# A change to a kernel

A Trainium2 kernel in raw Bass. Each change is traced through the code before it is run; then its result is given, and at the end why.

## The inputs

From the reference program:

~~~python
D_MODEL = 1024
BATCH = 1
SEQ = 512
DEPTH = 1
CTX_LEN = 256
GRID_W = 64
A_HEADS = 4
A_DK = 128
A_DV = 128
A_KW = A_HEADS * A_DK
A_VW = A_HEADS * A_DV
A_CHUNK = 64
B_WIDTH = 512
HYENA_ORDER = 2
HYENA_SHORT = 3
HYENA_EMB = 33
HYENA_BANDS = (HYENA_EMB - 1) // 2
HYENA_FFN = 64
HYENA_FAST_DECAY = 0.3
HYENA_SLOW_DECAY = 1.5
HYENA_TARGET = 1e-2
HYENA_SHIFT = 0.05
HYENA_L1_EPS = 1e-6
D_FF = 2816
N_MOD = 9
RMS_EPS = 1e-6
COL_V = 0
COL_FFW = COL_V + A_VW
COL_FBW = COL_FFW + A_KW
COL_Q = COL_FBW + A_KW
COL_G = COL_Q + A_KW
COL_HY = COL_G + A_VW
COL_MERGE = COL_HY + 3 * B_WIDTH
IN_COLS = COL_MERGE + 2 * D_MODEL
DEPTH_2 = 2
D_MIX = D_MODEL
HEAD_DIM = 64
CONV_CH = D_MIX // 4
CONV_K = 3
ATT_HEADS = D_MIX // 2 // HEAD_DIM
ATT_KV_HEADS = 2
ATT_GROUP = ATT_HEADS // ATT_KV_HEADS
WINDOW = 128
BLOCK = 128
GLA_HEADS = D_MIX // 4 // HEAD_DIM
GLA_DK = HEAD_DIM
GLA_DV = HEAD_DIM
GLA_RANK = 16
GLA_NORMALIZER = 16.0
GLA_CHUNK = 32
N_MOD_2 = 6
ROPE_BASE = 10000.0
def setup_inputs(seed=0):
    out = dict(first_inputs(seed))
    for name, value in second_inputs(seed + 1).items():
        if name != "x":
            out[name + "_2"] = value
    return out
def setup_inputs(seed=0):
    import zlib
    import numpy as np
    out = dict(_drawn_inputs(seed))
    spreads = {}
    factors = {'ctx': 8.0,
     'c_ctx': 8.0,
     'mod_b': 2.809,
     'hgrn_lb_logits': 8.0,
     'hyena_conv_b': 6.863,
     'hyena_freq1': 5.181,
     'hyena_freq2': 7.065,
     'b_mod_2': 2.707,
     'norm1_g_2': 3.669,
     'norm2_g_2': 18.112,
     'attn_sink_2': 64.0,
     'gla_gate_b_2': 5.022,
     'gla_norm_g_2': 37.866,
     'final_norm_g_2': 21.373}
    for name, (base, spread) in spreads.items():
        noise = np.random.default_rng([zlib.crc32(name.encode()), seed]).standard_normal(out[name].shape)
        drawn = base * np.exp(spread * noise) if base else spread * noise
        out[name] = __import__('jax').numpy.asarray(drawn.astype(out[name].dtype))
    for name, factor in factors.items():
        out[name] = (out[name] * factor).astype(out[name].dtype)
    return out
~~~

## The kernel

This version passes the check below. Parts that the changes do not touch are left out, as marked.

~~~python
from contextlib import ExitStack
from contextlib import contextmanager
import numpy as np
import concourse.bass as bass
from concourse import mybir
ALU = mybir.AluOpType
ACT = mybir.ActivationFunctionType
AX = mybir.AxisListType
F32 = mybir.dt.float32
F32R = mybir.dt.float32r
U8 = mybir.dt.uint8
I32 = mybir.dt.int32
P = 128
D = 1024
KC = D // P
NX = 512
NCTX = 256
NT = NX + NCTX
CH = P
XCH = NX // CH
ALLCH = NT // CH
F_THIRDS = (8, 8, 6)
DFF = sum(F_THIRDS) * P
EPS = 1e-6
# ... lines 25 to 28 left out
HD = 64
# ... lines 30 to 35 left out
VEC_AT = {}
# ... lines 37 to 41 left out
class Tally:
# ... lines 43 to 45 left out
    def now(self, name, more=0, share=1):
        base = self.n.get(name, 0) // share + more
        per = self.per.get(name, 0) // share
        return self.i * per + base if self.i is not None and per else base
    def passed(self, name, count=1):
        self.n[name] = self.n.get(name, 0) + count
    def next(self, name, count=1):
        self.passed(name, count)
        return self.now(name)
    @contextmanager
    def turns(self, i, turns, **per):
        before = dict(self.n)
# ... lines 58 to 65 left out
    def take(self, kind):
        self.passed(kind)
        return (self.n[kind] - 1) % 2
    def place(self, kind, back=0):
        return (self.n.get(kind, 0) - back) % 2
    def free(self, kind, back=0):
        return self.read(kind, back, 1)
    def read(self, kind, back=1, more=2):
        base = (self.n.get(kind, 0) - back) // 2 + more
        per = self.per.get(kind, 0) // 2
        return self.i * per + base if self.i is not None and per else base
def memory_map():
# ... lines 78 to 81 left out
        at[name] = top
        top += (words + 7) // 8 * 8
# ... lines 84 to 90 stand in the diff
        put(name, words)
    at["arena"] = top
    return at
def build(nc, ins, out, stop=None):
# ... lines 95 to 97 left out
    with ExitStack() as ctx:
# ... lines 99 to 101 left out
        def fixed(name, shape, dt=F32, parts=P):
            return at(name, shape, A[name], dt, parts)
        def arena(name, shape, words, dt=F32, parts=P):
            n = int(np.prod(shape)) if dt != U8 else int(np.prod(shape)) // 4
            assert words + n <= arena_words, (name, words, n, arena_words)
            return at(name, shape, A["arena"] + words, dt, parts)
        ident, ones, blk, rot = (fixed(n, [P]) for n in ("ident", "ones", "blk", "rot"))
        reset = fixed("reset", [NT])
        masks = fixed("masks", [2, 8, P], U8)
        amask = fixed("amask", [3 * P])
        vecs = fixed("vecs", [NVEC])
        mods = fixed("mods", [72, 2])
        cs = fixed("cs", [KC, 2])
        c4 = fixed("c4", [KC, 4], F32R)
        scv = fixed("scv", [KC, 2])
        hgv = fixed("hgv", [KC, 2])
        lb = fixed("lb", [4, 8])
# ... lines 119 to 124 stand in the diff
        wr_lo = fixed("wr_lo", [RING, D], F32R)
        H = fixed("H", [KC, NT])
        xx = (fixed("xx_hi", [KC, NX], F32R), fixed("xx_lo", [KC, NX], F32R))
        xc = (fixed("xc_hi", [KC, NCTX], F32R), fixed("xc_lo", [KC, NCTX], F32R))
# ... lines 129 to 132 left out
        xt = arena("xt", [2, NT], 16 * NT)
        rstd = arena("rstd", [NT], 18 * NT)
        sq = arena("sq", [2, NT], 16384)
        ssq = arena("ssq", [NT], 16384 + 2 * NT)
# ... lines 137 to 152 left out
        oab = (arena("oab_hi", [8, NX], 0, F32R), arena("oab_lo", [8, NX], 4096, F32R))
# ... lines 154 to 160 left out
        def unit_space(tag, w, toks, nsub):
            r = {}
            for name, shape in (("lf", [NT]), ("cum", [NT]), ("eq", [NT]), ("ek", [NT]), ("ktok", [NT]),
# ... lines 164 to 174 left out
        vtok1 = arena("vtok1", [ALLCH, 512], 8192)
# ... lines 176 to 182 stand in the diff
        mo = (arena("mo_hi", [8, NT], 0, F32R), arena("mo_lo", [8, NT], 8 * NT, F32R))
# ... lines 184 to 188 left out
        vtok2 = arena("vtok2", [ALLCH, 256], 12288)
        oacc2 = arena("oacc2", [2, NT], 13824)
        gg = arena("gg", [2, NT], 15360)
# ... lines 192 to 198 stand in the diff
        aq = arena("aq", [4, NT], 12288)
        akx = arena("akx", [NT], 12288 + 4 * NT)
        avt = arena("avt", [ALLCH, P], 12288 + 5 * NT)
# ... lines 202 to 210 left out
        def mslot(s):
            return ps[:, 2 + s, :]
        kdram = nc.dram_tensor("hyena_k", [18, P, 512], F32, kind="Internal").ap()
        n_tiles = ins["stream"].shape[0] if stop in (None, 9) else max(4, 4 + sum((72, 68, 64, 116, 28, 116, 28, 68, 0)[:stop]))
        def vec(name, i=0, n=1):
            a, _ = VEC_AT[name]
            return vecs[:, a + i:a + i + n]
        def semaphore(name):
            return ctx.enter_context(nc.semaphore(name))
        tile_hi = semaphore("tile_hi")
        tile_lo = semaphore("tile_lo")
        tile_used = semaphore("tile_used")
        misc_done = semaphore("misc_done")
        dve_step = semaphore("dve_step")
        act_step = semaphore("act_step")
# ... lines 226 to 233 left out
        root_ready = semaphore("root_ready")
# ... lines 235 to 248 left out
        decay_in = semaphore("decay_in")
        decay_ready = semaphore("decay_ready")
        ke_ready = semaphore("ke_ready")
        ex_in = semaphore("ex_in")
# ... lines 253 to 260 stand in the diff
        k_landed = semaphore("k_landed")
# ... lines 262 to 287 left out
        final_ready = semaphore("final_ready")
# ... lines 289 to 292 left out
        misc_free = [semaphore(f"misc_free{s}") for s in range(2)]
        k_stored = [semaphore(f"k_stored{s}") for s in range(4)]
        def tile_slot(tally):
            return tally.n.get("tile_used", 0) % RING
        def pe_tile(pe, tally, groups, order=None):
            s = tile_slot(tally)
            pe.wait_ge(tile_lo, tally.now("tile_used", 1))
# ... lines 300 to 313 left out
            tally.passed("tile_used")
# ... lines 315 to 317 left out
                pe.wait_ge(tile_lo, tally.now("tile_used", 1))
# ... lines 319 to 328 left out
                tally.passed("tile_used")
# ... lines 330 to 340 left out
        def pe_x_tiles(pe, tally, count, with_ctx, order=None):
# ... lines 342 to 344 left out
            ahead = tally.n["tile_used"] - 1 + RING
# ... lines 346 to 350 left out
                want = tally.i * (16 * tally.per["tile_used"] // RING) + want
            act.wait_ge(tile_used, tally.now("tile_used"))
# ... lines 353 to 355 left out
        def act_proj(act, tally, dst, n, func=ACT.Copy, done=None):
            tally.passed("tile_used")
            slot = tally.take("group")
            act.wait_ge(tile_used, tally.now("tile_used"))
# ... lines 360 to 369 left out
        def skip_tiles(tally, tiles, groups=None):
            tally.passed("tile_used", tiles)
# ... lines 372 to 378 left out
            pe.wait_ge(tile_lo, tally.now("tile_used", 1))
# ... lines 380 to 386 left out
            tally.passed("tile_used")
        def pe_mod_columns(pe, tally, row, back=1):
# ... lines 389 to 406 left out
                tally.passed("tile_used")
                split_tile(act, tally)
        def dve_mod_input(dve, tally):
            dve.wait_ge(c_hi, tally.next("c_hi"))
            dve.tensor_tensor(c4[:, :, 1:4:2], cs[:, :, :], c4[:, :, 0:4:2], ALU.subtract).then_inc(c_ready, 1)
# ... lines 412 to 414 left out
            dve.wait_ge(tile_used, tally.now("tile_used"))
            dve.tensor_copy(row[0:4, :], mslot(ms)[0:4, 0:512]).then_inc(misc_free[ms], 1)
            dve.wait_ge(misc_free[ms], tally.read("misc_done"))
        def dve_mod_columns(dve, tally, bias, m):
            ms = tally.take("misc_done")
            dve.wait_ge(misc_done, tally.now("misc_done"))
            dve.tensor_tensor(mods[:, bass.ds(m, 4), :], mslot(ms)[:, 0:8].rearrange("p (j v) -> p j v", v=2),
# ... lines 422 to 427 stand in the diff
            act.activation(sq[:, place:place + 1, 0:n], H[:, bass.ds(m, 1), 0:n], ACT.Square).then_inc(sq_ready, 1)
            act.wait_ge(sq_ready, tally.next("sq_ready"))
        def dve_sum_start(dve, tally):
            for half in range(2):
                dve.memset(ssq[:, half * NT // 2:(half + 1) * NT // 2], 0.0).then_inc(ssq_step, 1)
                dve.wait_ge(ssq_step, tally.next("ssq_step"))
        def dve_sum(dve, tally, place, n):
# ... lines 435 to 441 stand in the diff
                act.wait_ge(slot_free[tally.place("group", 2)], tally.read("group", 2))
                for m in range(KC):
                    act.wait_ge(ssq_step, tally.next("ssq_step"))
# ... lines 445 to 475 stand in the diff
                dve.tensor_scalar(scv[:, :, :], mods[:, 8 * scale:8 * scale + 8, :], 1.0, None, ALU.add
                    ).then_inc(dve_step, 1)
                dve.wait_ge(dve_step, tally.next("dve_step"))
                if gain is not None:
                    dve.tensor_tensor(scv[:, :, :], scv[:, :, :],
                                              gain.unsqueeze(2).broadcast_to([P, KC, 2]), ALU.mult
                                                  ).then_inc(dve_step, 1)
                    dve.wait_ge(dve_step, tally.next("dve_step"))
            if not summed:
# ... lines 485 to 526 stand in the diff
            if with_mod:
                pe.wait_ge(c_ready, tally.now("c_ready"))
# ... lines 529 to 552 left out
        def act_ffn(act, tally, with_ctx, with_mod=False, last=False):
# ... lines 554 to 561 left out
                        tally.passed("tile_used")
                        slot = tally.take("group")
                        act.wait_ge(slot_free[tally.place("group", 4)], tally.read("group", 4))
                        act.wait_ge(tile_used, tally.now("tile_used"))
# ... lines 566 to 569 left out
                        tally.passed("tile_used")
# ... lines 571 to 595 left out
        def dve_ffn(dve, tally, with_ctx, gate, factor, mod_bias=None):
# ... lines 597 to 606 left out
                        tally.passed("tile_used", int(mod))
                        skip_tiles(tally, 1)
                        tally.passed("tile_used", int(mod))
                        if mod and q == 1:
                            dve_mod_rows(dve, tally, rows[1])
                        tally.passed("tile_used")
                        slot = tally.take("group")
                        dve.wait_ge(slot_free[tally.place("group", 2)], tally.read("group", 2))
                        dve.wait_ge(tile_used, tally.now("tile_used"))
# ... lines 616 to 631 left out
                        tally.passed("tile_used", int(mod))
                        if mod and q == 3:
                            dve_mod_rows(dve, tally, rows[1])
                        tally.passed("tile_used")
                        slot = tally.take("group")
                        dve.wait_ge(tile_used, tally.now("tile_used"))
# ... lines 638 to 642 left out
        def dve_residual(dve, tally, slot, m, with_ctx):
            for v, (a, b) in enumerate(((0, NX), (NX, NT))[:2 if with_ctx else 1]):
                ins = dve.scalar_tensor_tensor(out=H[:, bass.ds(m, 1), a:b], in0=gslot(slot)[:, a:b].unsqueeze(1),
# ... lines 646 to 651 left out
        def chunks(ap):
            return ap.rearrange("p (c t) -> p c t", t=CH)
        def unit(space, u, per_direction):
            two = (space["eq"], space["lf"]), (space["ek"], space["ktok"])
            U = dict(space)
# ... lines 657 to 730 left out
        def act_decays(act, tally, U, scale):
            end = 0 if U["bw"] else CH - 1
# ... lines 733 to 760 left out
        def dve_cum(dve, tally, U):
            bw = U["bw"]
            cum, lf = U["cum"][:, :], U["lf"][:, :]
# ... lines 764 to 783 stand in the diff
            cum = halves(U["cum"][:, 0:toks], b)
            n = toks // (2 * b)
            a = cum[:, :, 1, 0:1] if U["bw"] else cum[:, :, 0, b - 1:b]
            a = a.broadcast_to([P, n, b])
            first, second = cum[:, :, 0, :], cum[:, :, 1, :]
            if U["bw"]:
                upper, lower = (first, a), (a, second)
            else:
                upper, lower = (a, first), (second, a)
            dve.tensor_tensor(x[:, :, 0, :], *upper, ALU.subtract).then_inc(ex_in, 1)
            dve.tensor_tensor(x[:, :, 1, :], *lower, ALU.subtract).then_inc(ex_in, 1)
# ... lines 795 to 798 left out
            dve.tensor_tensor(U["ek"][:, :], U["ek"][:, :], k[:, :], ALU.mult).then_inc(ke_ready, 1)
# ... lines 800 to 802 left out
        def dve_unit(dve, tally, U, q, k, nsub, toks, oacc, ahead, head):
# ... lines 804 to 827 left out
                dve.tensor_tensor(chunks(U["P"][:, j, 0:toks]), chunks(mslot(ms)[:, 0:toks]),
                                            ident[:, :].unsqueeze(1).broadcast_to([P, nch, CH]), ALU.mult
                                                ).then_inc(misc_free[ms], 1)
# ... lines 831 to 835 left out
            add = mslot(ms)
            for n_, c in enumerate(order[:5]):
# ... lines 838 to 845 left out
                else:
                    ins = dve.scalar_tensor_tensor(out=dst, in0=U["S"][:, n_, :], scalar=U["dec"][:, c:c + 1], in1=src,
# ... lines 848 to 868 left out
            if not bw:
                ins = dve.tensor_copy(oacc, mslot(ms)[:, 0:toks])
            else:
# ... lines 872 to 920 stand in the diff
            pe.wait_ge(misc_free[place], tally.free("misc_done"))
# ... lines 922 to 929 left out
            pe.wait_ge(misc_free[place], tally.free("misc_done"))
# ... lines 931 to 1021 left out
        def dve_filters(dve, tally):
# ... lines 1023 to 1046 left out
            bias = VEC_AT["mod_b"][0]
            for o in range(2):
                for g in range(2 if o == 0 else 0):
                    tally.passed("tile_used", 4)
# ... lines 1051 to 1078 left out
                    tally.passed("tile_used", 4)
# ... lines 1080 to 1091 left out
        def pe_values(pe, tally, count, vt, order=None):
# ... lines 1093 to 1121 left out
        def pe_hgrn(pe, tally):
# ... lines 1123 to 1128 left out
            for u in range(8):
# ... lines 1130 to 1133 left out
                def head(nxt=u + 1):
                    return pe_unit_head(pe, tally, unit(u1, nxt, 4)) if nxt < 8 else None
# ... lines 1136 to 1142 stand in the diff
            act.wait_ge(tile_used, tally.now("tile_used"))
            act.activation(unit(u1, u, 4)["lf"][:, :], gslot(slot)[:, 0:NT], ACT.Sigmoid
# ... lines 1145 to 1147 left out
        def act_log_forget(act, tally, u):
            lf = unit(u1, u, 4)["lf"][:, :]
            act.wait_ge(f_ready, tally.next("f_ready"))
            act.activation(lf, lf, ACT.Ln).then_inc(lf_ready, 1)
            act.wait_ge(lf_ready, tally.next("lf_ready"))
        def act_hgrn(act, tally):
# ... lines 1154 to 1173 left out
            act.dma_start(dft[:, :, :], ins["dft"]).then_inc(dft_landed, 16)
# ... lines 1175 to 1181 stand in the diff
            dve.wait_ge(slot_free[tally.place("group", 1)], tally.read("group"))
            dve.tensor_scalar(f, f, lb[:, 3, u:u + 1], lb[:, 2, u:u + 1], ALU.mult, ALU.add).then_inc(dve_step, 1)
            dve.wait_ge(dve_step, tally.next("dve_step"))
            dve.tensor_scalar(k1[u % 2][:, :], f, -1.0, 1.0, ALU.mult, ALU.add).then_inc(f_ready, 1)
            dve.wait_ge(f_ready, tally.next("f_ready"))
        def dve_hgrn(dve, tally):
            a = vec("lbl", 0, 8)
            b = vec("lbl", 8, 8)
            dve.tensor_tensor(lb[:, 2, :], a, b, ALU.max).then_inc(dve_step, 1)
            dve.wait_ge(dve_step, tally.next("dve_step"))
            dve.tensor_tensor(lb[:, 0, :], a, lb[:, 2, :], ALU.subtract).then_inc(dve_step, 1)
# ... lines 1193 to 1214 left out
            for u in range(8):
# ... lines 1216 to 1223 left out
                dve_unit(dve, tally, unit(u1, u, 4), q1[:, u % 4, :], k1[u % 2][:, :], 1, NX, oacc1[:, u % 4, :],
# ... lines 1225 to 1231 stand in the diff
            for g in range(4):
                for o in range(2):
                    pe.wait_ge(hv_ready, tally.next("hv_ready"))
                    place = tally.place("misc_done")
                    pe.wait_ge(misc_free[place], tally.free("misc_done"))
                    m = mslot(place)
                    for t in range(4):
                        last = pe.transpose(m[:, t * P:(t + 1) * P], hv[:, 0, t * P:(t + 1) * P], ident[:, :])
# ... lines 1240 to 1281 left out
        def dve_hyena(dve, tally):
            dve.memset(hp[:, :, 0:514:513], 0.0).then_inc(edge_ready, 1)
            dve.wait_ge(edge_ready, 1)
            for g in range(4):
                skip_tiles(tally, 3)
                dve.wait_ge(slot_free[tally.place("group", 1)], tally.read("group"))
                for j in range(3):
# ... lines 1289 to 1292 left out
                    for tap in (1, 2):
                        ins = dve.scalar_tensor_tensor(out=hv[:, j, :], in0=hp[:, j, tap:tap + NX],
# ... lines 1295 to 1367 left out
                        tally.passed("tile_used")
                        slot = tally.take("group")
                        act.wait_ge(slot_free[tally.place("group", 3 + half)], tally.read("group", 3 + half))
                        act.wait_ge(tile_used, tally.now("tile_used"))
# ... lines 1372 to 1396 left out
                    tally.passed("tile_used")
# ... lines 1398 to 1400 left out
                            dve.wait_ge(tile_used, tally.now("tile_used"))
# ... lines 1402 to 1414 left out
                    tally.passed("tile_used")
                    slot = tally.take("group")
                    dve.wait_ge(tile_used, tally.now("tile_used"))
# ... lines 1418 to 1427 left out
        def pe_gla(pe, tally, toks):
# ... lines 1429 to 1447 left out
            for u in range(4):
# ... lines 1449 to 1452 left out
                def head(nxt=u + 1):
# ... lines 1454 to 1460 stand in the diff
            act.dma_start(gatew[:, :, :], ins["gatew"][layer]).then_inc(gate_landed, 16)
            act.dma_start(lrw[:, :, :], ins["lrw"][layer]).then_inc(lrw_landed, 16)
            act.wait_ge(lrw_landed, 16 * (layer + 1))
            act.activation(lrs[0][:, :, :], lrw[:, :, :], ACT.Copy).then_inc(lrw_hi, 1)
# ... lines 1465 to 1467 left out
            for t in range(2):
                tally.passed("tile_used")
                slot = tally.take("group")
                act.wait_ge(tile_used, tally.now("tile_used"))
                act.activation(gq[:, t, :], gslot(slot)[:, 0:NT], ACT.Copy, scale=HD ** -0.5
# ... lines 1473 to 1479 left out
            def soft(u, place, count):
                U = unit(u2, u, 2)
# ... lines 1482 to 1487 left out
                act.activation(x, x, ACT.Ln, bias=1.0).then_inc(ge_ready, 1)
# ... lines 1489 to 1491 left out
            for u in range(4):
                gate = []
                def ahead(li, nxt=u + 1):
# ... lines 1495 to 1497 left out
                        soft(nxt, *gate)
# ... lines 1499 to 1505 stand in the diff
            dve.wait_ge(lrw_hi, tally.next("lrw_hi"))
            dve.tensor_tensor(lrs[1][:, :, :], lrw[:, :, :], lrs[0][:, :, :], ALU.subtract).then_inc(lrw_ready, 1)
# ... lines 1508 to 1513 left out
            dve.tensor_copy(small[:, 0:1], vec("final_w")).then_inc(lr_ready, 1)
# ... lines 1515 to 1522 left out
                dve.tensor_scalar(unit(u2, u, 2)["lf"][:, :], mslot(ms)[:, 0:NT], vec("gate_b", 4 * layer + u), None,
                                  ALU.add).then_inc(misc_free[ms], 1)
                dve.wait_ge(misc_free[ms], tally.read("misc_done"))
            def log_gate(u):
                U = unit(u2, u, 2)
                dve.wait_ge(ge_ready, tally.next("ge_ready"))
                dve.scalar_tensor_tensor(out=U["lf"][:, :], in0=U["lf"][:, :], scalar=0.0, in1=U["ek"][:, :],
                                         op0=ALU.min, op1=ALU.subtract).then_inc(dve_step, 1)
# ... lines 1531 to 1536 left out
            for u in range(4):
# ... lines 1538 to 1543 left out
                        dve_cum(dve, tally, unit(u2, nxt, 2))
                def head(nxt=u + 1):
# ... lines 1546 to 1552 stand in the diff
                    act_proj(act, tally, cv[:, j, t, 0:toks], toks)
            for t in range(2):
                act.wait_ge(conv_ready, tally.next("conv_ready"))
                act.activation(mo[0][:, t, 0:toks], cy[:, 0:toks], ACT.Copy).then_inc(ohi_ready, 1)
                act.wait_ge(ohi_ready, tally.next("ohi_ready"))
        def dve_conv2(dve, tally, layer, toks):
# ... lines 1559 to 1564 left out
            for t in range(2):
                for a, b, sh in parts:
                    ins = dve.tensor_tensor(cu[:, a + sh:b + sh], cv[:, 0, t, a:b], cv[:, 1, t, a:b], ALU.mult)
# ... lines 1568 to 1668 left out
        def act_attention(act, tally, layer, toks):
# ... lines 1670 to 1685 left out
            def expo(i):
# ... lines 1687 to 1697 left out
                if lk:
                    act.activation(pr[:, i % 2, NCTX:NCTX + lk * P], sl[:, i % 2, 0:lk * P], ACT.Exp,
                                              bias=neg, scale=ATT_SCALE, accum_out=sums[:, 0:1]).then_inc(act_step, 1)
# ... lines 1701 to 1820 left out
                    tally.passed("tile_used")
                    slot = tally.take("group")
                    dve.wait_ge(tile_used, tally.now("tile_used"))
# ... lines 1824 to 1828 left out
        first = [(vecs[:, :], ins["vecs"]), (fz[:, :], ins["fz"]), (fw1[:, :], ins["fw1"]), (fw2[:, :], ins["fw2"]),
# ... lines 1830 to 1897 left out
        def _(act):
            tally = Tally()
            act.wait_ge(first_landed, 16 * len(first))
            for s in range(RING):
                act.wait_ge(landed[s], 16)
                act.activation(wr_hi[:, s, :], raw[:, s, :], ACT.Copy).then_inc(tile_hi, 1)
                act.wait_ge(tile_hi, tally.next("tile_hi"))
            for stage in stages:
                if stage == "filters":
                    act_filters(act, tally)
                elif stage == "block1_ffn1":
# ... lines 1909 to 1921 stand in the diff
                elif stage[:-1] == "block2_mix":
                    toks = NT if stage[-1] == "0" else NX
                    layer = int(stage[-1])
                    if layer == 0:
                        act.wait_ge(ctx2_landed, 16)
                        act.wait_ge(final_ready, tally.next("final_ready", KC))
                    act_norm(act, tally, True, summed=layer == 1)
                    act_gla(act, tally, layer, toks)
                    act_conv2(act, tally, toks)
                    act_attention(act, tally, layer, toks)
# ... lines 1932 to 1938 stand in the diff
        @block.vector
        def _(dve):
            tally = Tally()
            for j, place in enumerate((*slot_free, *misc_free)):
                dve.memset(small[:, 56 + j:57 + j], 0.0).then_inc(place, 1)
            dve.wait_ge(first_landed, 16 * len(first))
            for stage in stages:
                if stage == "filters":
                    dve_filters(dve, tally)
                    dve.wait_ge(third_landed, 16 * len(third))
                    for m in range(KC):
                        dve.tensor_tensor(H[:, m, 0:NX], H[:, m, 0:NX], pos[:, m, :], ALU.add).then_inc(dve_step, 1)
# ... lines 1951 to 1966 left out
                elif stage[:-1] == "block2_mix":
# ... lines 1968 to 1971 left out
                    dve_norm(dve, tally, True, 0, 1, gain=vec("n1g", 8 * layer, 8),
                             summed=layer == 1)
# ... lines 1974 to 1990 left out
ATT_SCALE = HD ** -0.5
# ... lines 1992 to 2014 left out
def _tables():
# ... lines 2016 to 2066 left out
    S = -np.sin(a)
    S[:, 0] = np.where(n % 2 == 0, 1.0, -1.0)
    t["dft"] = np.concatenate([C, S], 1).reshape(4, P, 1024).transpose(1, 0, 2).astype(np.float32).copy()
    inv = np.concatenate([2 * C, 2 * S], 1)
# ... lines 2071 to 2104 left out
    for layer in range(2):
# ... lines 2106 to 2162 left out
~~~

## The check

Each version is built for the chip and then run in the instruction-level simulator with its race detector on. The run must end, and the outputs must be finite and agree with the reference within bounds. A version can fail by a data race, a semaphore race, a deadlock, NaN or inf, wrong values, a read of memory that it has not written, or a refusal by the build. The simulator fills memory that was never written with NaN and refuses most reads of bytes that still belong to an earlier tile. The race detector takes semaphore waits and drains, with what follows from them, as order. Queue order serves between TensorE's matmuls and transposes, except in the row-tile case below; on another engine it does not order a compute instruction's write after an earlier compute instruction's read, whatever the distance. It also counts as data races, when nothing orders them, two engines on one PSUM bank and 32-partition quadrant, reads included; two matmuls from different row tiles of one tiling mode into one bank and quadrant; and two Pool instructions in which different Q7 cores both read or both write the same 16 partitions, the cores being counted from each operand's start partition. A wait on an engine's compute instruction covers its earlier compute instructions. Most reads of SBUF or PSUM bytes last written under another tensor's name are refused, padding included.

## Change 1, to the kernel above

~~~diff
--- before.py
+++ after.py
@@ -84,7 +84,7 @@
     for name, words in (
         ("ident", P), ("ones", P), ("blk", P), ("rot", P), ("reset", NT), ("masks", 2 * 8 * P // 4),
         ("amask", 3 * P), ("vecs", NVEC), ("mods", 144), ("cs", 16), ("c4", 32),
-        ("scv", 16), ("hgv", 16), ("lb", 32), ("small", 64), ("mx", 48), ("dec", 16), ("lrs", 512),
+        ("scv", 16), ("hgv", 16), ("lb", 32), ("small", 64), ("mx", 48), ("dec", 16), ("inv", 32), ("lrs", 512),
         ("raw", RING * D), ("wr_hi", RING * D), ("wr_lo", RING * D),
         ("H", KC * NT), ("xx_hi", KC * NX), ("xx_lo", KC * NX), ("xc_hi", KC * NCTX), ("xc_lo", KC * NCTX),
     ):
@@ -119,6 +119,7 @@
         small = fixed("small", [64])
         mx = fixed("mx", [ATT_HEADS, 6])
         dec = fixed("dec", [2, 8])
+        inv = fixed("inv", [32])
         lrs = (at("lrs_hi", [KC, 32], A["lrs"], F32R), at("lrs_lo", [KC, 32], A["lrs"] + 256, F32R))
         raw = fixed("raw", [RING, D])
         wr_hi = fixed("wr_hi", [RING, D], F32R)
@@ -176,7 +177,7 @@
         q1 = arena("q1", [4, NX], 11264)
         oacc1 = arena("oacc1", [4, NX], 13312)
         g1s = arena("g1s", [4, NX], 15360)
-        hn = arena("hn", [3, NX], 17408)
+        hsq1 = arena("hsq1", [4, NX], 2048)
         masks32 = arena("masks32", [2, 8, P], 15360, I32)
         yy = (arena("y_hi", [8, NX], 8192, F32R), arena("y_lo", [8, NX], 12288, F32R))
         mg = arena("mg", [4, NX], 16384)
@@ -192,7 +193,7 @@
         lr = arena("lr", [NT], 16896, parts=32)
         gatew = arena("gatew", [4, P], 17664, parts=32)
         lrw = arena("lrw", [KC, 32], 18176)
-        hn2 = arena("hn2", [3, NT], 0)
+        hsq2 = arena("hsq2", [2, NT], 0)
         cv = arena("cv", [3, 2, NT], 12288)
         cu = arena("cu", [772], 12288 + 6 * NT)
         cy = arena("cy", [NT], 12288 + 6 * NT + 776)
@@ -253,8 +254,7 @@
         ex_out = semaphore("ex_out")
         z_ready = semaphore("z_ready")
         nsq_ready = semaphore("nsq_ready")
-        nroot_ready = semaphore("nroot_ready")
-        oraw_ready = semaphore("oraw_ready")
+        inv_ready = semaphore("inv_ready")
         ohi_ready = semaphore("ohi_ready")
         mix_ready = semaphore("mix_ready")
         dft_landed = semaphore("dft_landed")
@@ -422,6 +422,44 @@
                               vecs[:, bass.ds(m + bias, 4)].unsqueeze(2).broadcast_to([P, 4, 2]), ALU.add
                 ).then_inc(misc_free[ms], 1)
             dve.wait_ge(misc_free[ms], tally.read("misc_done"))
+        def pe_token_sums(pe, tally, squares, columns):
+            place = tally.place("misc_done")
+            pe.wait_ge(misc_free[place], tally.free("misc_done"))
+            m = mslot(place)
+            at_chunk = 0
+            for sq_part, n in squares:
+                for c in range(n // P):
+                    last = pe.matmul(m[:, 2 * at_chunk:2 * at_chunk + 2], sq_part[:, c * P:(c + 1) * P], columns,
+                                     start=True, stop=True)
+                    at_chunk += 1
+            last.then_inc(misc_done, 1)
+            tally.passed("misc_done")
+        def pe_spread(pe, tally, first, n, groups=1):
+            place = tally.place("misc_done")
+            pe.wait_ge(misc_free[place], tally.free("misc_done"))
+            m = mslot(place)
+            for c in range(n // P):
+                for half in range(groups):
+                    k = 2 * (first + c) + half
+                    f = slice(half * HD, (half + 1) * HD) if groups == 2 else slice(0, P)
+                    last = pe.matmul(m[f, c * P:(c + 1) * P], inv[:, k:k + 1].broadcast_to([P, P // groups]),
+                                     ident[:, :], start=True, stop=True)
+            last.then_inc(misc_done, 1)
+            tally.passed("misc_done")
+        def act_root(act, tally, columns):
+            tally.take("misc_done")
+            act.wait_ge(misc_free[tally.place("misc_done", 1)], tally.read("misc_done"))
+            act.activation(inv[:, 0:columns], inv[:, 0:columns], ACT.Sqrt).then_inc(root_ready, 1)
+            act.wait_ge(root_ready, tally.next("root_ready"))
+        def dve_inverse(dve, tally, columns, width):
+            ms = tally.take("misc_done")
+            dve.wait_ge(misc_done, tally.now("misc_done"))
+            dve.tensor_scalar(inv[:, 0:columns], mslot(ms)[:, 0:columns], 1.0 / width, EPS, ALU.mult, ALU.add
+                ).then_inc(misc_free[ms], 1)
+            dve.wait_ge(misc_free[ms], tally.read("misc_done"))
+            dve.wait_ge(root_ready, tally.next("root_ready"))
+            dve.reciprocal(inv[:, 0:columns], inv[:, 0:columns]).then_inc(inv_ready, 1)
+            dve.wait_ge(inv_ready, tally.next("inv_ready"))
         def act_square(act, tally, m, place, n):
             act.wait_ge(slot_free[tally.place("group", 1)], tally.read("group", 1))
             act.wait_ge(ssq_step, tally.next("ssq_step"))
@@ -435,7 +473,7 @@
             dve.wait_ge(sq_ready, tally.next("sq_ready"))
             dve.tensor_tensor(ssq[:, 0:n], ssq[:, 0:n], sq[:, place, 0:n], ALU.add).then_inc(ssq_step, 1)
             dve.wait_ge(ssq_step, tally.next("ssq_step"))
-        def act_norm(act, tally, with_ctx, final=False, summed=False):
+        def act_norm(act, tally, with_ctx, shift=0, final=False, summed=False):
             n = NT if with_ctx else NX
             if not summed:
                 act.wait_ge(slot_free[tally.place("group", 1)], tally.read("group", 1))
@@ -445,31 +483,30 @@
                     act.activation(sq[:, m % 2, 0:n], H[:, m, 0:n], ACT.Square).then_inc(sq_ready, 1)
                     act.wait_ge(sq_ready, tally.next("sq_ready"))
                 tally.passed("ssq_step", 2)
-            tally.take("misc_done")
-            act.wait_ge(misc_free[tally.place("misc_done", 1)], tally.read("misc_done"))
-            act.activation(rstd[:, 0:n], rstd[:, 0:n], ACT.Sqrt).then_inc(root_ready, 1)
-            act.wait_ge(root_ready, tally.next("root_ready"))
+            act_root(act, tally, 2 * n // P)
+            ms = tally.take("misc_done")
+            act.wait_ge(misc_done, tally.now("misc_done"))
+            act.activation(rstd[:, 0:n], mslot(ms)[:, 0:n], ACT.Copy).then_inc(misc_free[ms], 1)
+            act.wait_ge(misc_free[ms], tally.read("misc_done"))
             if final:
                 return
             for m in range(KC):
                 act.wait_ge(xt_ready, tally.next("xt_ready"))
-                ins = act.activation(xx[0][:, m, :], xt[:, m % 2, 0:NX], ACT.Copy)
+                ins = act.activation(xx[0][:, m, :], xt[:, m % 2, 0:NX], ACT.Identity,
+                                     bias=mods[:, 8 * shift + m, 0:1])
                 if with_ctx:
                     ins.then_inc(act_step, 1)
                     act.wait_ge(act_step, tally.next("act_step"))
-                    ins = act.activation(xc[0][:, m, :], xt[:, m % 2, NX:NT], ACT.Copy)
+                    ins = act.activation(xc[0][:, m, :], xt[:, m % 2, NX:NT], ACT.Identity,
+                                         bias=mods[:, 8 * shift + m, 1:2])
                 ins.then_inc(xhi_ready, 1)
                 act.wait_ge(xhi_ready, tally.next("xhi_ready"))
         def pe_norm(pe, tally, with_ctx):
+            n = NT if with_ctx else NX
             pe.wait_ge(ssq_step, tally.next("ssq_step", KC + 2))
-            place = tally.place("misc_done")
-            pe.wait_ge(misc_free[place], tally.free("misc_done"))
-            m = mslot(place)
-            last = pe.matmul(m[:, 0:NX], ones[:, :], ssq[:, 0:NX], start=True, stop=True)
-            if with_ctx:
-                last = pe.matmul(m[:, NX:NT], ones[:, :], ssq[:, NX:NT], start=True, stop=True)
-            last.then_inc(misc_done, 1)
-            tally.passed("misc_done")
+            pe_token_sums(pe, tally, [(ssq, n)], ones[:, 0:2])
+            pe.wait_ge(inv_ready, tally.next("inv_ready"))
+            pe_spread(pe, tally, 0, n)
         def dve_norm(dve, tally, with_ctx, shift=0, scale=0, gain=None, final=None, summed=False):
             n = NT if with_ctx else NX
             if final is None:
@@ -485,42 +522,40 @@
                 dve_sum_start(dve, tally)
                 for m in range(KC):
                     dve_sum(dve, tally, m % 2, n)
-            ms = tally.take("misc_done")
-            dve.wait_ge(misc_done, tally.now("misc_done"))
-            dve.tensor_scalar(rstd[:, 0:n], mslot(ms)[:, 0:n], 1.0 / D, EPS, ALU.mult, ALU.add
-                ).then_inc(misc_free[ms], 1)
-            dve.wait_ge(misc_free[ms], tally.read("misc_done"))
-            dve.wait_ge(root_ready, tally.next("root_ready"))
-            dve.reciprocal(rstd[:, 0:n], rstd[:, 0:n]).then_inc(dve_step, 1)
-            dve.wait_ge(dve_step, tally.next("dve_step"))
+            dve_inverse(dve, tally, 2 * n // P, D)
+            tally.take("misc_done")
+            dve.wait_ge(misc_free[tally.place("misc_done", 1)], tally.read("misc_done"))
             def low(m):
                 dve.wait_ge(xhi_ready, tally.next("xhi_ready"))
-                ins = dve.tensor_tensor(xx[1][:, m, :], xt[:, m % 2, 0:NX], xx[0][:, m, :], ALU.subtract)
+                ins = dve.scalar_tensor_tensor(out=xx[1][:, m, :], in0=xt[:, m % 2, 0:NX],
+                                               scalar=mods[:, 8 * shift + m, 0:1], in1=xx[0][:, m, :],
+                                               op0=ALU.add, op1=ALU.subtract)
                 if with_ctx:
-                    ins = dve.tensor_tensor(xc[1][:, m, :], xt[:, m % 2, NX:NT], xc[0][:, m, :], ALU.subtract)
+                    ins = dve.scalar_tensor_tensor(out=xc[1][:, m, :], in0=xt[:, m % 2, NX:NT],
+                                                   scalar=mods[:, 8 * shift + m, 1:2], in1=xc[0][:, m, :],
+                                                   op0=ALU.add, op1=ALU.subtract)
                 ins.then_inc(x_ready, 1)
                 dve.wait_ge(x_ready, tally.next("x_ready"))
             for m in range(KC):
                 if final is not None:
-                    dve.tensor_tensor(H[:, m, 0:n], H[:, m, 0:n], rstd[:, 0:n], ALU.mult).then_inc(dve_step, 1)
-                    dve.wait_ge(dve_step, tally.next("dve_step"))
-                    dve.tensor_scalar(H[:, m, 0:n], H[:, m, 0:n], final[:, m:m + 1], None, ALU.mult
-                        ).then_inc(final_ready, 1)
-                    dve.wait_ge(final_ready, tally.next("final_ready"))
+                    dve.scalar_tensor_tensor(out=H[:, m, 0:n], in0=H[:, m, 0:n], scalar=final[:, m:m + 1],
+                                             in1=rstd[:, 0:n], op0=ALU.mult, op1=ALU.mult).then_inc(final_ready, 1)
+                    tally.passed("final_ready")
                     continue
-                dve.tensor_tensor(xt[:, m % 2, 0:n], H[:, m, 0:n], rstd[:, 0:n], ALU.mult).then_inc(dve_step, 1)
-                dve.wait_ge(dve_step, tally.next("dve_step"))
-                ins = dve.tensor_scalar(xt[:, m % 2, 0:NX], xt[:, m % 2, 0:NX], scv[:, m, 0:1],
-                                          mods[:, 8 * shift + m, 0:1], ALU.mult, ALU.add)
+                ins = dve.scalar_tensor_tensor(out=xt[:, m % 2, 0:NX], in0=H[:, m, 0:NX], scalar=scv[:, m, 0:1],
+                                               in1=rstd[:, 0:NX], op0=ALU.mult, op1=ALU.mult)
                 if with_ctx:
-                    ins = dve.tensor_scalar(xt[:, m % 2, NX:NT], xt[:, m % 2, NX:NT], scv[:, m, 1:2],
-                                              mods[:, 8 * shift + m, 1:2], ALU.mult, ALU.add)
+                    ins = dve.scalar_tensor_tensor(out=xt[:, m % 2, NX:NT], in0=H[:, m, NX:NT],
+                                                   scalar=scv[:, m, 1:2], in1=rstd[:, NX:NT],
+                                                   op0=ALU.mult, op1=ALU.mult)
                 ins.then_inc(xt_ready, 1)
                 dve.wait_ge(xt_ready, tally.next("xt_ready"))
                 if m:
                     low(m - 1)
             if final is None:
                 low(KC - 1)
+            else:
+                dve.wait_ge(final_ready, tally.now("final_ready"))
         def pe_ffn(pe, tally, with_ctx, with_mod=False):
             x_before = tally.n.get("x_ready", 0)
             tally.passed("x_ready", KC)
@@ -764,20 +799,18 @@
             if not bw:
                 dve.tensor_tensor_scan(cum, reset[:, :], lf, 0.0, ALU.mult, ALU.add).then_inc(dve_step, 1)
                 dve.wait_ge(dve_step, tally.next("dve_step"))
-                end = CH - 1
+                last = chunks(cum)[:, :, CH - 1:CH].broadcast_to([P, ALLCH, CH])
+                dve.tensor_tensor(chunks(U["ek"][:, :]), last, chunks(cum), ALU.subtract).then_inc(decay_in, 1)
+                dve.wait_ge(decay_in, tally.next("decay_in"))
             else:
-                fwd = U["ek"][:, :]
+                fwd = U["ktok"][:, :]
                 dve.tensor_tensor_scan(fwd, reset[:, :], lf, 0.0, ALU.mult, ALU.add).then_inc(dve_step, 1)
                 dve.wait_ge(dve_step, tally.next("dve_step"))
+                dve.tensor_tensor(U["ek"][:, :], fwd, lf, ALU.subtract).then_inc(dve_step, 1)
+                dve.wait_ge(dve_step, tally.next("dve_step"))
                 total = chunks(fwd)[:, :, CH - 1:CH].broadcast_to([P, ALLCH, CH])
-                dve.tensor_tensor(chunks(cum), total, chunks(fwd), ALU.subtract).then_inc(dve_step, 1)
-                dve.wait_ge(dve_step, tally.next("dve_step"))
-                dve.tensor_tensor(cum, cum, lf, ALU.add).then_inc(dve_step, 1)
-                dve.wait_ge(dve_step, tally.next("dve_step"))
-                end = 0
-            last = chunks(cum)[:, :, end:end + 1].broadcast_to([P, ALLCH, CH])
-            dve.tensor_tensor(chunks(U["ek"][:, :]), last, chunks(cum), ALU.subtract).then_inc(decay_in, 1)
-            dve.wait_ge(decay_in, tally.next("decay_in"))
+                dve.tensor_tensor(chunks(cum), total, chunks(U["ek"][:, :]), ALU.subtract).then_inc(decay_in, 1)
+                dve.wait_ge(decay_in, tally.next("decay_in"))
         def dve_seam(dve, tally, U, li, toks):
             b = LEVELS[li]
             x = halves(U["ex"][:, li % 2, 0:toks], b)
@@ -872,49 +905,43 @@
                 ins = dve.tensor_tensor(oacc, mslot(ms)[:, 0:toks], oacc, ALU.add)
             ins.then_inc(misc_free[ms], 1)
             dve.wait_ge(misc_free[ms], tally.read("misc_done"))
-        def pe_head_norm(pe, tally, count, n, mat, sqt):
+        def pe_head_norm(pe, tally, count, n, groups, columns, squares):
+            pe.wait_ge(nsq_ready, tally.next("nsq_ready", count))
+            pe_token_sums(pe, tally, [(squares[:, h, :], n) for h in range(count)], columns)
+            pe.wait_ge(inv_ready, tally.next("inv_ready"))
             for h in range(count):
-                pe.wait_ge(nsq_ready, tally.next("nsq_ready"))
-                place = tally.place("misc_done")
-                pe.wait_ge(misc_free[place], tally.free("misc_done"))
-                m = mslot(place)
-                last = pe.matmul(m[:, 0:NX], mat, sqt[:, 0, 0:NX], start=True, stop=True)
-                if n > NX:
-                    last = pe.matmul(m[:, NX:n], mat, sqt[:, 0, NX:n], start=True, stop=True)
-                last.then_inc(misc_done, 1)
-                tally.passed("misc_done")
-        def act_head_norm(act, tally, count, n, sqt, oacc, out_pair, first):
+                pe_spread(pe, tally, h * n // P, n, groups)
+        def act_head_norm(act, tally, count, n, squares, oacc, gates, out_pair, first):
+            act.wait_ge(misc_free[tally.place("misc_done", 1)], tally.read("misc_done"))
             for h in range(count):
-                act.wait_ge(misc_free[tally.place("misc_done", 1)], tally.read("misc_done"))
-                act.activation(sqt[:, 0, 0:n], oacc[:, h, 0:n], ACT.Square).then_inc(nsq_ready, 1)
+                act.activation(squares[:, h, 0:n], oacc[:, h, 0:n], ACT.Square).then_inc(nsq_ready, 1)
                 act.wait_ge(nsq_ready, tally.next("nsq_ready"))
-                tally.take("misc_done")
-                act.wait_ge(misc_free[tally.place("misc_done", 1)], tally.read("misc_done"))
-                act.activation(sqt[:, 1, 0:n], sqt[:, 1, 0:n], ACT.Sqrt).then_inc(nroot_ready, 1)
-                act.wait_ge(nroot_ready, tally.next("nroot_ready"))
-                act.wait_ge(oraw_ready, tally.next("oraw_ready"))
-                act.activation(out_pair[0][:, first + h, 0:n], sqt[:, 2, 0:n], ACT.Copy).then_inc(ohi_ready, 1)
+            act_root(act, tally, 2 * count * n // P)
+            for h in range(count):
+                ms = tally.take("misc_done")
+                act.wait_ge(misc_free[ms], tally.read("misc_done"))
+                act.activation(out_pair[0][:, first + h, 0:n], gates[:, h, 0:n], ACT.Copy).then_inc(ohi_ready, 1)
                 act.wait_ge(ohi_ready, tally.next("ohi_ready"))
-        def dve_head_norm(dve, tally, count, n, width, sqt, oacc, gates, w, out_pair, first):
+        def dve_head_norm(dve, tally, count, n, width, oacc, gates, w, out_pair, first):
+            for h in range(count):
+                dve.scalar_tensor_tensor(out=gates[:, h, 0:n], in0=oacc[:, h, 0:n], scalar=w, in1=gates[:, h, 0:n],
+                                         op0=ALU.mult, op1=ALU.mult).then_inc(dve_step, 1)
+                dve.wait_ge(dve_step, tally.next("dve_step"))
+            dve_inverse(dve, tally, 2 * count * n // P, width)
+            def low(h):
+                dve.wait_ge(ohi_ready, tally.next("ohi_ready"))
+                dve.tensor_tensor(out_pair[1][:, first + h, 0:n], gates[:, h, 0:n], out_pair[0][:, first + h, 0:n],
+                                  ALU.subtract).then_inc(mix_ready, 1)
+                dve.wait_ge(mix_ready, tally.next("mix_ready"))
             for h in range(count):
                 ms = tally.take("misc_done")
                 dve.wait_ge(misc_done, tally.now("misc_done"))
-                dve.tensor_scalar(sqt[:, 1, 0:n], mslot(ms)[:, 0:n], 1.0 / width, EPS, ALU.mult, ALU.add
+                dve.tensor_tensor(gates[:, h, 0:n], gates[:, h, 0:n], mslot(ms)[:, 0:n], ALU.mult
                     ).then_inc(misc_free[ms], 1)
                 dve.wait_ge(misc_free[ms], tally.read("misc_done"))
-                dve.wait_ge(nroot_ready, tally.next("nroot_ready"))
-                dve.reciprocal(sqt[:, 1, 0:n], sqt[:, 1, 0:n]).then_inc(dve_step, 1)
-                dve.wait_ge(dve_step, tally.next("dve_step"))
-                dve.tensor_tensor(sqt[:, 2, 0:n], oacc[:, h, 0:n], sqt[:, 1, 0:n], ALU.mult).then_inc(dve_step, 1)
-                dve.wait_ge(dve_step, tally.next("dve_step"))
-                dve.scalar_tensor_tensor(out=sqt[:, 2, 0:n], in0=sqt[:, 2, 0:n], scalar=w,
-                                                    in1=gates[:, h, 0:n], op0=ALU.mult, op1=ALU.mult
-                                                        ).then_inc(oraw_ready, 1)
-                dve.wait_ge(oraw_ready, tally.next("oraw_ready"))
-                dve.wait_ge(ohi_ready, tally.next("ohi_ready"))
-                dve.tensor_tensor(out_pair[1][:, first + h, 0:n], sqt[:, 2, 0:n],
-                                             out_pair[0][:, first + h, 0:n], ALU.subtract).then_inc(mix_ready, 1)
-                dve.wait_ge(mix_ready, tally.next("mix_ready"))
+                if h:
+                    low(h - 1)
+            low(count - 1)
         def pe_filters(pe, tally):
             pe.wait_ge(c_ready, tally.next("c_ready"))
             place = tally.place("misc_done")
@@ -1136,7 +1163,7 @@
                 ktok_ready = pe_unit(pe, tally, unit(u1, u, 4), q1[:, h, :], k1[u % 2][:, :],
                                      lambda c, h=h: vtok1[:, c, h * P:(h + 1) * P], 1, NX, ktok_ready, ahead, head)
             pe_x_tiles(pe, tally, 4, False)
-            pe_head_norm(pe, tally, 4, NX, ones[:, :], hn)
+            pe_head_norm(pe, tally, 4, NX, 1, ones[:, 0:2], hsq1)
         def act_forget(act, tally, u):
             tally.passed("tile_used")
             slot = tally.take("group")
@@ -1175,7 +1202,7 @@
             act.dma_start(idft[:, :, :], ins["idft"]).then_inc(dft_landed, 16)
             for h in range(4):
                 act_proj(act, tally, g1s[:, h, :], NX, ACT.Silu)
-            act_head_norm(act, tally, 4, NX, hn, oacc1, oab, 0)
+            act_head_norm(act, tally, 4, NX, hsq1, oacc1, g1s, oab, 0)
         def dve_forget(dve, tally, u):
             skip_tiles(tally, 1)
             f = unit(u1, u, 4)["lf"][:, :]
@@ -1225,7 +1252,7 @@
                          ahead, head if u < 7 else None)
             skip_tiles(tally, 4)
             dve.wait_ge(slot_free[tally.place("group", 1)], tally.read("group"))
-            dve_head_norm(dve, tally, 4, NX, P, hn, oacc1, g1s, vec("hgrn_w"), oab, 0)
+            dve_head_norm(dve, tally, 4, NX, P, oacc1, g1s, vec("hgrn_w"), oab, 0)
         def pe_hyena(pe, tally):
             pe.wait_ge(dft_landed, 32)
             pe_x_tiles(pe, tally, 3, False)
@@ -1454,7 +1481,7 @@
                     return pe_unit_head(pe, tally, unit(u2, nxt, 2)) if nxt < 4 else None
                 ktok_ready = pe_unit(pe, tally, unit(u2, u, 2), gq[:, t, :], gk[:, t, :],
                                      lambda c, t=t: vtok2[:, c, t * P:(t + 1) * P], 2, toks, ktok_ready, ahead, head)
-            pe_head_norm(pe, tally, 2, toks, blk[:, :], hn2)
+            pe_head_norm(pe, tally, 2, toks, 2, blk[:, 0:P:HD], hsq2)
         def act_gla(act, tally, layer, toks):
             with_ctx = toks == NT
             act.wait_ge(arena_free, tally.next("arena_free"))
@@ -1499,7 +1526,7 @@
                     elif nxt < 4 and li == 6:
                         act_unit_head(act, tally, unit(u2, nxt, 2), toks, 1.0 / 16.0)
                 act_unit(act, tally, unit(u2, u, 2), 2, toks, 1.0 / 16.0, ahead)
-            act_head_norm(act, tally, 2, toks, hn2, oacc2, mo, 6)
+            act_head_norm(act, tally, 2, toks, hsq2, oacc2, gg, mo, 6)
         def dve_gla(dve, tally, layer, toks):
             dve.tensor_copy(small[:, 0:1], vec("final_w")).then_inc(arena_free, 1)
             dve.wait_ge(arena_free, tally.next("arena_free"))
@@ -1546,7 +1573,7 @@
                     dve_unit_head(dve, tally, unit(u2, nxt, 2), gq[:, nxt % 2, :], gk[:, nxt % 2, :], toks)
                 dve_unit(dve, tally, unit(u2, u, 2), gq[:, u % 2, :], gk[:, u % 2, :], 2, toks,
                          oacc2[:, u % 2, 0:toks], ahead, head if u < 3 else None)
-            dve_head_norm(dve, tally, 2, toks, HD, hn2, oacc2, gg, vec("gla_w", layer), mo, 6)
+            dve_head_norm(dve, tally, 2, toks, HD, oacc2, gg, vec("gla_w", layer), mo, 6)
         def act_conv2(act, tally, toks):
             for j in range(3):
                 for t in range(2):
@@ -1909,13 +1936,13 @@
                     act_norm(act, tally, True)
                     act_ffn(act, tally, True)
                 elif stage == "block1_mix":
-                    act_norm(act, tally, True, summed=True)
+                    act_norm(act, tally, True, 3, summed=True)
                     act_hgrn(act, tally)
                     act_hyena(act, tally)
                     act_merge(act, tally)
                 elif stage == "block1_ffn2":
                     act_mod_input(act, tally, "cvec2")
-                    act_norm(act, tally, False, summed=True)
+                    act_norm(act, tally, False, 6, summed=True)
                     act_ffn(act, tally, False, with_mod=True)
                     act.dma_start(H[:, :, NX:NT], ins["ctx2"]).then_inc(ctx2_landed, 16)
                     act_norm(act, tally, False, final=True, summed=True)
@@ -1932,7 +1959,7 @@
                     act_out2(act, tally, toks)
                 elif stage[:-1] == "block2_ffn":
                     with_ctx = stage[-1] == "0"
-                    act_norm(act, tally, with_ctx, summed=True)
+                    act_norm(act, tally, with_ctx, 3, summed=True)
                     act_ffn(act, tally, with_ctx, with_mod=with_ctx, last=not with_ctx)
                 elif stage == "final":
                     act_norm(act, tally, False, final=True, summed=True)
~~~

### Trace

1. Hunks in order.
- Memory map: `("inv", 32)` is added (128 bytes per partition) and `inv` is allocated.
- `hn` (17408, 1536 words) becomes `hsq1` [4, NX] at 2048..4096. `hn2` [3, NT] at 0 becomes `hsq2` [2, NT] at 0..1536.
- Semaphores: `nroot_ready` and `oraw_ready` go, `inv_ready` arrives.
- New helpers `pe_token_sums`, `pe_spread`, `act_root`, `dve_inverse` use the misc PSUM slots and `inv`.
- The norms: two misc slots instead of one; `rstd` is written by ACT; the shift moves into ACT's bias and DVE's `low`; the final form is fused.
- `dve_cum`: the backward scan goes into `U["ktok"]`, one operation fewer.
- Head norms: 1 + count misc uses instead of count, in place on `gates`.
- Call sites: shifts 0, 3, 6 for ACT, and new arguments.

2. Space. The map grows by 32 words, two semaphores go and one comes. The removed `hn` ended at 18944; `hsq1` ends at 4096 and `ssq` at 18688. The total cannot be formed (NVEC and RING are hidden), and the growth is small.

3. Is the token-sum matmul right? `pe.matmul(m[:, 2c:2c+2], sq_part[:, cP:(c+1)P], columns)` gives, by lhsT.T @ rhs, token t on partition t with the column sums. For the norm with n = 768, c runs 0, 1, ..., 5 and columns 0..11 are written; `2 * n // P` is 12. For hgrn, 4 heads of 4 chunks write 0..31, which fills `inv` exactly. For gla with 768 tokens, 2 × 6 chunks give 24 columns, and `blk[:, 0:P:HD]` takes columns 0 and 64, the two halves. Each matmul has start=True, which clears bits but no data (the Trainium skill's PSUM page), and nothing accumulates, so earlier columns survive.

4. Is the spread right? The stationary operand is `inv[:, k:k+1].broadcast_to([P, 128 or 64])`, the moving one `ident`; out[i, j] = inv[j, k]. With groups = 1, k = 2(first+c): head 3 of hgrn has first = 12, last k = 30. With groups = 2, half 1 writes partitions 64..127 with k odd, the sum over partitions 64..127. Output start 64 is a legal column tile; K is 128 in both, so there are no different row tiles. A step of 0 in an fp32 stationary operand is forbidden by nothing that the Trainium skill states; the engine takes step/count pairs. The chunk of 128 columns never crosses a bank: c = 3 ends at 512, c = 4 starts the next.

5. Do the misc counts agree? Norm: PE passes 2; ACT takes one in `act_root`, one itself; DVE takes one in `dve_inverse`, one itself. Head norm with count 4: PE 1 + 4, ACT 1 + 4, DVE 1 + 4; count 2: 3 each. Take n = 0 at the start: token sums use slot 0, waiting for `free` = 1 (the initial memset). DVE evacuates, slot 0 becomes 2, and `read` with n = 1 is 0 + 2 = 2. The spread takes slot 1, waits for 1; ACT's Copy makes it 2, and n = 2 gives (1)//2 + 2 = 2. Agreement. Later parities shift, but `place`, `free` and `read` all follow the same tally.

6. In the norm ACT, too, now increments `misc_free`. Can a wait be met by another engine's increment? Use k+1 of a slot is written by PE only after waiting for use k's increment, and the next evacuation waits for that `misc_done`. Thus the increments are chained, whichever engine posts them.

7. `root_ready` and `inv_ready`: one of each per `act_root` / `dve_inverse`; PE takes `inv_ready` once in `pe_norm` and once in `pe_head_norm`. `nsq_ready` advances by count on both sides. No cycle: squares → sums → DVE scale → ACT root → DVE reciprocal → PE spread → evacuation.

8. `inv` overwritten by the next `dve_inverse`: did PE finish reading it? In a norm DVE waits for ACT's `misc_free`, which followed `misc_done` of the spread; in a head norm DVE waits for `misc_done` of the last spread. Ordered. Every column that `Sqrt` and `reciprocal` read was just written by the scale.

9. `rstd` by ACT: `act.activation(rstd, mslot(ms)[:, 0:n], ACT.Copy)` after waiting for `misc_done`; ACT also waited for its own `root_ready`, so its earlier reads are covered. DVE reads `rstd` after `misc_free[...] >= read`. PSUM has one reader at a time.

10. Shift. Before, xt = H·rstd·scv + shift. Now xt lacks the shift; ACT writes `Identity` with `bias=mods[:, 8*shift+m, ...]`, and `low` computes (xt + shift) − hi. The pair still sums to the old value. Identity is listed among the filler functions of every table set. ACT's read of `mods` follows `xt_ready`, which covers DVE's earlier writes; a later DVE write follows `xhi_ready`. The DVE shift arguments for block1 and block2_ffn are left out; the shift, scale, gate order makes 0, 3, 6 and 0, 3 the natural values, and the printed block2_mix call `0, 1` agrees with ACT's 0.

11. xt reuse: iteration m writes xt[m%2]; `low(m-2)` ran in iteration m−1 and waited for both ACT's and its own read. The final branch updates disjoint m, then waits for all KC; on one engine the increments come in order, and `final_ready` has the same count.

12. Head norm. DVE's `gates = oacc·w·gates` follows the `slot_free` wait in hgrn for `g1s`, and for gla follows the whole unit chain. ACT squares `oacc` at the same time: reads only. The spread multiplies with one PSUM input, legal. ACT copies `gates` after `misc_free`; `low(h)` waits for `ohi_ready`. Nothing rewrites gates[h] after that.

13. Overlap: does `hsq1` collide with `oab_hi`? Heads 0..3 write words 0..2047 of `oab_hi`, so 2048..4095 is untouched until hyena. `oab_lo` starts at 4096. `hsq2` 0..1535 against `mo_hi` heads 6, 7 at 4608..6143: apart. Conv2 later writes mo_hi[0..1] over `hsq2`; ACT by then has waited for results that follow PE's sums. ACT's first square waits for the last misc evacuation, which follows the last unit's PE reads and earlier DVE work. Every byte PE reads of `hsq1` was written by the squares under that name.

14. `dve_cum` backward. Old: cum = total − fwd + lf, ek = cum[0] − cum; at t = 0 the reset gives fwd = lf, so cum[0] = total and ek = fwd − lf. New: ek = fwd − lf, cum = total − ek. Equal. `decay_in` still rises once per call, now on the write of cum, with the ek write waited for before it.

15. Is `U["ktok"]` free then? `dve_cum` runs ahead for unit u+1 while unit u is in progress. The printed `two = (space["eq"], space["lf"]), (space["ek"], space["ktok"])` shows buffers that change roles between units, so the next ktok would be the other buffer of its pair, the current ek, spent early (by the transposes). The exact assignment is left out, so a race with PE's read is not shown by the printed lines.

16. Weighing: counts, arithmetic and overlays close. The riskiest new access is the scan into the next unit's `ktok`, closed only as far as the `two` pairs show; next comes the ACT shift matching hidden DVE calls. The forecast is that the version passes, with a data race at the scan as the main alternative.

Verdict before the run: it passes the check (chance of passing: 77 in 100).

### Result

The version failed with a data race.

~~~text
RaceCondition: Single-core race (core 0)
WRITE(cv_154) without proper synchronization with prior op READ(gg_149) which is DVE instruction #1332, but this WRITE is only synchronized with DVE instructions through #1331.
Prior Instruction I-21683 : DVE TensorTensor wait:S[ohi_ready]>=9 out=[dt.float32r@mo_lo_134_set+4608:[[6144, 128], [1, 768]]] in=[dt.float32@gg_149_set:[[1536, 128], [1, 768]], dt.float32r@mo_hi_133_set+4608:[[6144, 128], [1, 768]]] op=AluOpType.subtract  update:S[mix_ready]++1
Current Instruction I-15446 : ACT Activation wait:S[tile_used]>=333 out=[dt.float32@cv_154_set+3072:[[4608, 128], [1, 768]]] in=[dt.float32@ps_set:[[4096, 128], [1, 768]], 0, 1, 0] func=ActivationFunctionType.Copy  update:S[slot_free0]++1
~~~

## Trying a fix

The prior line is DVE's low(0): it reads gg[0] and writes mo_lo at word 4608 = 6*768. The current line is ACT's act_conv2 projection into cv at 3072 = 4*768, so j = 2, t = 0. Its arena word is 12288 + 3072 = 15360, gg's first; t = 1 covers gg[1]. The change made `low` read `gates`, which it did not read before. DVE evacuates head 1 (#1331), then runs low(0) (#1332). ACT's last DVE wait in the norm is `misc_free` for head 1, and it never waits for a low. ACT needs a signal after low(count - 1). ACT's `mix_ready` count rests on left-out lines, so a new semaphore is safer. Placed in the shared norm helpers, it also protects g1s.

~~~diff
--- before.py
+++ after.py
@@ -256,4 +256,5 @@
         nsq_ready = semaphore("nsq_ready")
         inv_ready = semaphore("inv_ready")
+        gates_free = semaphore("gates_free")
         ohi_ready = semaphore("ohi_ready")
         mix_ready = semaphore("mix_ready")
@@ -923,4 +924,5 @@
                 act.activation(out_pair[0][:, first + h, 0:n], gates[:, h, 0:n], ACT.Copy).then_inc(ohi_ready, 1)
                 act.wait_ge(ohi_ready, tally.next("ohi_ready"))
+            act.wait_ge(gates_free, tally.next("gates_free"))
         def dve_head_norm(dve, tally, count, n, width, oacc, gates, w, out_pair, first):
             for h in range(count):
@@ -943,4 +945,6 @@
                     low(h - 1)
             low(count - 1)
+            dve.tensor_copy(inv[:, 0:1], inv[:, 1:2]).then_inc(gates_free, 1)
+            dve.wait_ge(gates_free, tally.next("gates_free"))
         def pe_filters(pe, tally):
             pe.wait_ge(c_ready, tally.next("c_ready"))
~~~

The copy follows DVE's wait for the last `mix_ready`, so ACT's `gates_free` wait orders both gg reads before any cv write. Both engines count one per head norm. DVE's last `low` needs only `ohi_ready`, posted before ACT waits, so no cycle arises. `inv` is idle: DVE waited for the last spread. The semaphore total returns to that of the passing version. The remaining risk is a later fault, after this point of layer 0, hidden until now. Chance of passing: 86 in 100.

The patched version passed the check.

The run confirms that ACT's wait on `gates_free` closes the reported race and leaves no other failure in the check; the patched version was not run on a chip. The patch cures the fault. It orders more than the reported race needs: the `cv` projections with j = 0 and 1 now also wait for the last `low`, though they do not touch `gg`. In block 1, ACT's hyena work waits as well; that code is partly left out, so its need is not proven.

## Why change 1 failed

The race detector's rule decides: a write needs a wait that covers the earlier read on the other engine, directly or through other waits. The Trainium skill's big-picture page calls unsynced access by independent engines a real hazard. Before the change, the low part read `sqt[:, 2]` in `hn2` at 0, and ACT's `oraw_ready` wait covered the last read of `gates`. A chip could corrupt `mo_lo`, though four projections come first, so a hit may be rare (not run).

The trace in hindsight. Step 12 went wrong: "Nothing rewrites gates[h] after that." It looked up no arena neighbours of `gg`, and `act_conv2` writes all of `cv` straight after `act_gla`.

Step 13 tested overlays of the new `hsq1` and `hsq2` only. The lifetime of an old buffer that the change extended was not tested. The step even followed ACT into conv2, but only for `mo_hi`. Listing ACT's waits after the last `misc_free` would have shown that none covers `low(0)` or `low(1)`.

Step 15 named a different race, the scan into `U["ktok"]`. The patched version keeps that line and passes, so the check found no race there. Which buffer becomes the next `ktok` is not in the printed lines, as the step itself says. Step 16's "overlays close" carried the gap of steps 12 and 13 into the forecast. The slot counts of step 5 and the ranges in steps 2 and 13 recount correctly.

To carry over. When a change makes an existing arena buffer hold a later result, so that its last read moves to a later instruction, list every tensor whose word range covers it and check that the next write to it is ordered after the new last read, on another engine by a wait that covers the read directly or through other waits.
